# A change to a kernel

A Trainium2 kernel in raw Bass. Each change is traced through the code before it is run; then its result is given, and at the end why.

## The inputs

From the reference program:

~~~python
D_MODEL = 1024
BATCH = 1
SEQ = 512
DEPTH = 2
N_A = DEPTH // 2
N_B = DEPTH - N_A
N_VRES = max(N_A - 1, 0)
HEAD_DIM = 64
N_HEADS = D_MODEL // HEAD_DIM
D_FF = 4 * D_MODEL
DECAY_LORA = 64
AAA_LORA = 64
MV_LORA = 32
GATE_LORA = 160
Q_BLOCK = 128
N_MOD = 6
NORM_EPS = 1e-6
GN_EPS = 64e-5
L2_EPS = 1e-12
DEPTH_2 = 1
DN_HEADS = 8
DN_HEAD_DIM = 128
DN_WIDTH = DN_HEADS * DN_HEAD_DIM
CONV_K = 5
CHUNK = 64
MLA_HEADS = 8
Q_LORA = 512
KV_LORA = 256
NOPE_DIM = 128
ROPE_DIM = 64
V_DIM = 128
QK_DIM = NOPE_DIM + ROPE_DIM
MLA_WIDTH = MLA_HEADS * V_DIM
ROPE_THETA = 10000.0
N_EXPERTS = 16
CAPACITY_FACTOR = 2
D_EXPERT = 1024
N_BRANCHES = 2
EPS = 1e-6
IN_SPLITS = (3 * DN_WIDTH,
             DN_WIDTH,
             2 * DN_HEADS,
             2 * DN_HEADS,
             Q_LORA,
             KV_LORA,
             ROPE_DIM,
             N_BRANCHES * D_MODEL)
N_IN = sum(IN_SPLITS)
_drawn_inputs = setup_inputs
def setup_inputs(seed=0):
    out = dict(first_inputs(seed))
    for name, value in second_inputs(seed + 1).items():
        if name != "x":
            out[name + "_2"] = value
    return out
def setup_inputs(seed=0):
    import zlib
    import numpy as np
    out = dict(_drawn_inputs(seed))
    spreads = {}
    factors = {'rw_w1': 8.0,
     'rw_w2': 8.0,
     'rw_kk': 5.01,
     'rw_ka': 4.448,
     'rw_lnw': 4.926,
     'rw_lnb': 8.0,
     'kv_norm_g': 8.0,
     'kv_mod_b': 8.0,
     'kv_kg': 8.0,
     'fx_qg': 8.0,
     'final_g': 2.766,
     'b_mod_2': 3.941,
     'g_mix_2': 5.59,
     'a_log_2': 2.767,
     'dn_o_gain_2': 7.481,
     'q_gain_2': 8.0,
     'w_uq_2': 4.487,
     'kv_gain_2': 8.0,
     'g_ffn_2': 4.936}
    for name, (base, spread) in spreads.items():
        noise = np.random.default_rng([zlib.crc32(name.encode()), seed]).standard_normal(out[name].shape)
        drawn = base * np.exp(spread * noise) if base else spread * noise
        out[name] = __import__('jax').numpy.asarray(drawn.astype(out[name].dtype))
    for name, factor in factors.items():
        out[name] = (out[name] * factor).astype(out[name].dtype)
    return out
~~~

## The kernel

This version passes the check below. Parts that the changes do not touch are left out, as marked.

~~~python
import numpy as np
from contextlib import ExitStack
import concourse.bass as bass
from concourse import mybir
F32 = mybir.dt.float32
I32 = mybir.dt.int32
ALU = mybir.AluOpType
ACT = mybir.ActivationFunctionType
AX = mybir.AxisListType.X
P = 128
T = 512
D = 1024
KT = 8
EXPM05 = float(np.exp(-0.5))
MUL, ADD, SUB = ALU.mult, ALU.add, ALU.subtract
COPY, SQUARE, EXP, LN = ACT.Copy, ACT.Square, ACT.Exp, ACT.Ln
# ... lines 17 to 25 left out
        assert self.known or key not in self.at, key
# ... lines 27 to 33 left out
        key = key if isinstance(key, tuple) else (key,)
# ... lines 35 to 40 left out
class Engine:
    def __init__(self, e):
        self.e, self.passed = e, {}
    def wait_ge(self, sem, value):
        if value > self.passed.get(id(sem), 0):
            self.passed[id(sem)] = value
            self.e.wait_ge(sem, value)
    def tt(self, o, x, y, op):
        return self.e.tensor_tensor(o, x, y, op)
    def ts(self, o, x, s1, s2, op0, op1):
        return self.e.tensor_scalar(o, x, s1, s2, op0, op1) if op1 is not None else self.e.tensor_scalar(o, x, s1, None, op0)
    def stt(self, o, x, s, y, op0, op1, **kw):
        return self.e.scalar_tensor_tensor(out=o, in0=x, scalar=s, in1=y, op0=op0, op1=op1, **kw)
    def mm(self, o, l, r, start, stop):
        return self.e.matmul(o, l, r, start=start, stop=stop, skip_group_check=True)
    def tr(self, o, i, ident):
        return self.e.transpose(o, i, ident)
    def act(self, o, i, func, scale=1.0, bias=0.0, accum=None):
        if accum is not None:
            return self.e.activation(o, i, func, bias=bias, scale=scale, accum_out=accum)
        return self.e.activation(o, i, func, bias=bias, scale=scale)
    def ln_exp(self):
        self.e.preload_act_table_set("natural_log_exp_and_others")
    def dma(self, o, i):
        return self.e.dma_start(o, i)
def woven(*streams):
    live = list(streams)
    while live:
        for s in list(live):
            if next(s, StopIteration) is StopIteration:
                live.remove(s)
def run(stream):
    for _ in stream:
        pass
def chain(*streams):
    for s in streams:
        yield from s
def idle(n):
    for _ in range(n):
        yield
# ... lines 81 to 93 left out
def consts():
# ... lines 95 to 110 left out
    half = np.zeros((128, 1024))
# ... lines 112 to 121 left out
    both = lambda lower, upper: np.where(up, upper, lower)
    out["d_incl"] = (i // 64 == j // 64) & both(j <= i, j >= i)
    out["d_low"], out["d_high"] = np.broadcast_to(j < 64, (128, 128)), np.broadcast_to(j >= 64, (128, 128))
    out["d_tri"] = np.concatenate([both(jj <= ii, jj >= ii), -1.0 * both(jj < ii, jj > ii)], axis=1)
    out["d_neg"] = np.concatenate([np.where(both(jj <= ii, jj >= ii), 0.0, -1e30), np.zeros((128, 64))], axis=1)
    above0 = (jj == ii) | ((jj // 2 == ii // 2) & (jj > ii))
    out["d_eye"] = np.concatenate([jj == ii, both(below0, above0)], axis=1)
    turned = [np.tile(m[:64].T, (2, 1)) for m in lev64]
    for n in range(0, 6, 2):
        out[f"d_lev{n}"] = np.concatenate([both(lev64[q], turned[q]) for q in (n, n + 1)], axis=1)
# ... lines 132 to 137 left out
    return {n: k for k, n in enumerate(names)}, arr, half[:16].astype(np.float32)
# ... lines 139 to 149 left out
        before, self.held[k] = self.held[k], key
        self.count[k] += 16 * parts
        self.at[key] = (k, self.count[k])
        return k, before
    def __getitem__(self, key):
        return self.at.get(key, (0, 0))
def rows128(w):
    return w.rearrange("(k p) n -> p k n", p=P)
def program(nc, a, out):
    ctx = ExitStack()
    with ctx:
        def sb(name, cols, dt=F32):
            return ctx.enter_context(nc.sbuf_tensor(name, [P, cols], dt))
        def new_sem(name):
# ... lines 164 to 170 stand in the diff
        BK = [ctx.enter_context(nc.psum_tensor(f"bank{i}", [P, 512], F32)) for i in range(8)]
        X = sb("X", 4096)
        H = sb("H", 4096)
        W = sb("W", NS * 2048)
        NCON = CON["r_mask"] * 128
        con = sb("con", NCON)
        cols = sb("cols", NCOL)
        mods = sb("mods", 48 * 3 + 16 + 64)
        ARENA = 28608
        A = sb("A", ARENA)
        SM = sb("SM", 3072)
        cact = sb("cact", 32)
        xpark = nc.dram_tensor("xpark", (P, 4096), F32, kind="Internal").ap()
        def kt(v, k=KT):
            return v.rearrange("p (k t) -> p k t", k=k)
        x3, h3 = kt(X[:, :]), kt(H[:, :])
        def C(name, n=128):
            k = CON[name] * 128
            return con[:, k:k + n]
        def col(name, k=0, n=1):
            o, w = COL[name]
            return cols[:, o + k:o + k + n]
        class Carve:
            def __init__(self, at=0):
                self.at = at
            def __call__(self, n):
                self.at += n
                assert self.at <= ARENA, self.at
                return A[:, self.at - n:self.at]
# ... lines 200 to 204 left out
        def load(sp, key, *parts):
# ... lines 206 to 210 left out
            for off, rows, shape, src in parts:
                sp.dma(wv(k, off, rows, shape), src).then_inc(ring.sems[k], 16)
# ... lines 213 to 217 left out
        def sp_start(sp):
            sp.dma(con[:, :], a["const"][:, 0:NCON]).then_inc(s_in, 16)
            sp.dma(cols[:, :], a["cols"]).then_inc(s_in, 16)
            sp.dma(xtok, a["x"].rearrange("(t p) d -> p t d", p=P)).then_inc(s_x, 16)
        def pe_start(pe):
            pe.wait_ge(s_in, 32)
            pe.wait_ge(s_x, 16)
# ... lines 225 to 230 left out
        def ac_start(ac):
            ac.wait_ge(s_in, 32)
            for k in range(KT):
                ac.wait_ge(s_pe, npe["x", k])
                ac.act(x3[:, k, :], BK[k % 4][:, :], COPY).then_inc(s_ac, nac("x", k))
            ac.act(cact[:, 16:24], col("c", 0, 8), ACT.Sigmoid).then_inc(s_ac, nac("sig", 0))
            ac.act(cact[:, 24:32], col("c_2", 0, 8), ACT.Sigmoid).then_inc(s_ac, nac("sig", 1))
        def dv_start(dv):
            dv.wait_ge(s_in, 32)
            for i, name in enumerate(("c", "c_2")):
                dv.wait_ge(s_ac, nac["sig", i])
                dv.tt(cact[:, 8 * i:8 * i + 8], col(name, 0, 8), cact[:, 16 + 8 * i:24 + 8 * i], MUL).then_inc(s_dv, ndv("c", i))
        def sp_mod(sp, key, w, n, on_pe=()):
# ... lines 244 to 251 left out
        def dv_mod(dv, key, o, n, cc, bias, bc, on_pe=()):
# ... lines 253 to 275 left out
            dv.tt(o, BK[bc][:, 0:n // 128], bias, ADD).then_inc(s_dv, ndv("mod", key))
            yield
        def pe_mod(pe, key, n, cc, bc, on_pe=(), after=None):
# ... lines 279 to 310 left out
        def ac_mod(ac, key, on_pe):
            for i, g in enumerate(on_pe):
# ... lines 313 to 315 left out
                ac.act(rowp[0:1, :], BK[4 + g % 2][0:1, :], COPY).then_inc(s_ac, nac("rowp", key, g))
# ... lines 317 to 327 left out
        EPS = mods[:, 223:224]
        def ac_squares(ac, key, k):
# ... lines 330 to 332 left out
            ac.act(SQA if k == 0 else sqb[:, (k % 2) * 512:(k % 2) * 512 + 512], x3[:, k, :], SQUARE).then_inc(s_ac, nac("sq", key, k))
# ... lines 334 to 338 left out
        def pe_squares(pe, key, b):
# ... lines 340 to 342 left out
            pe.mm(BK[b][:, :], C("ones"), sqb[:, 512:1024], False, True).then_inc(s_pe, npe("ss", key))
        def ac_rstd(ac, key, b):
            ac.ln_exp()
            ac.wait_ge(s_pe, npe["ss", key])
            ac.act(rstd, BK[b][:, :], LN, scale=1.0 / D, bias=EPS).then_inc(s_ac, nac())
            ac.wait_ge(s_ac, nac.n)
            ac.act(rstd, rstd, EXP, scale=-0.5).then_inc(s_ac, nac("rstd", key))
# ... lines 350 to 357 left out
        def ac_ss(ac, key, src, nk, o):
            for k in range(0, nk, 2):
# ... lines 360 to 362 left out
                ac.act(sqb[:, 0:512], src[:, k, :], SQUARE).then_inc(s_ac, nac("sq", key, k))
            ac.ln_exp()
            ac.wait_ge(s_dv, ndv["var", key])
            ac.act(o, o, LN).then_inc(s_ac, nac())
            ac.wait_ge(s_ac, nac.n)
            ac.act(o, o, EXP, scale=-0.5).then_inc(s_ac, nac("rstd", key))
# ... lines 369 to 381 left out
        def ac_normed(ac, key, o3, gain, sh):
            for k in range(KT):
                ac.wait_ge(s_dv, ndv["nx", key, k])
                ac.act(o3[:, k, :], o3[:, k, :], ACT.Identity, scale=gain[:, k:k + 1], bias=sh[:, k:k + 1]).then_inc(s_ac, nac("nm", key, k))
# ... lines 386 to 390 left out
        def dv_norm(dv, key, g, sc):
            dv_gain(dv, gs, g, sc)
            dv.wait_ge(s_ac, nac["rstd", key])
            for k in range(KT):
                dv.tt(h3[:, k, :], x3[:, k, :], rstd, MUL).then_inc(s_dv, ndv("nx", key, k))
        def sp_proj(sp, key, w, nk, n, width=256):
            for n0 in range(0, n, width):
                wd = min(width, n - n0)
                load(sp, ("pj", key, n0), (0, (0, P), (nk, wd), rows128(w[:, n0:n0 + wd])))
                for c in range(0, wd, 128):
                    yield
        def pe_proj(pe, key, src3, nk, n, banks, emptied, normed=None, width=256):
            j = 0
            for n0 in range(0, n, width):
                wd = min(width, n - n0)
                lk = ("pj", key, n0)
                k, there = ring[lk]
                pe.wait_ge(ring.sems[k], there)
                v = wv(k, 0, (0, P), (nk, wd))
                for c in range(0, wd, 128):
                    cw = min(128, wd - c)
                    b = banks[j % len(banks)]
                    if j >= len(banks):
                        pe.wait_ge(*emptied(j - len(banks)))
                    for kk in range(nk):
                        if j == 0 and normed is not None:
                            pe.wait_ge(s_ac, nac["nm", normed, kk])
                        m = pe.mm(BK[b][0:cw, :], v[:, kk, c:c + cw], src3[:, kk, :], kk == 0, kk == nk - 1)
                    if c + 128 >= wd:
                        npe.mark_next("free", *lk)
                    m.then_inc(s_pe, npe("pj", key, j))
                    j += 1
                    yield
        def dv_residual(dv, key, gate, n=KT):
            for j in range(n):
                dv.wait_ge(s_pe, npe["pj", key, j])
                dv.stt(x3[:, j, :], BK[j % 2][:, :], gate[:, j:j + 1], x3[:, j, :], MUL, ADD).then_inc(s_dv, ndv("res", key, j))
        cv = Carve()
# ... lines 429 to 507 left out
        cv = Carve(3 * 4096 + 512 + 1024)
# ... lines 509 to 522 left out
        half = [slice(0, 64), slice(64, 128)]
# ... lines 524 to 647 left out
                dv.e.tensor_tensor_scan(Lb[:, s], C("ones", 64), Lw[:, s], 0.0, ADD, ADD).then_inc(s_dv, ndv())
# ... lines 649 to 819 left out
                dv.e.tensor_copy(TT, bank8(x)).then_inc(s_dv, ndv("tt", ct, lev))
# ... lines 821 to 866 left out
        def ac_chain(ac, ct):
            for c in range(8):
                ac.wait_ge(s_pe, npe["xs", ct, c])
                ac.act(XS, BK[6][:, 0:64], COPY).then_inc(s_ac, nac("xs", ct, c))
# ... lines 871 to 876 left out
                ac.act(UU, BK[6][:, 64:128], COPY).then_inc(s_ac, nac("uu", ct, c))
# ... lines 878 to 901 left out
        def pe_post(pe, ct, left):
# ... lines 903 to 906 left out
            pe.mm(BK[3][:, :], C("blk"), Yb, True, True).then_inc(s_pe, npe("mean", ct))
# ... lines 908 to 911 left out
            pe.mm(BK[3][:, :], C("blk"), t2, True, True).then_inc(s_pe, npe("yvar", ct))
# ... lines 913 to 922 left out
        def ac_post(ac, ct):
# ... lines 924 to 926 left out
            ac.act(Yb, BK[7][:, :], COPY).then_inc(s_ac, nac("y", ct))
            yield from idle(4)
            ac.wait_ge(s_dv, ndv["yc", ct])
            ac.act(t2, Yb, SQUARE).then_inc(s_ac, nac("ysq", ct))
# ... lines 931 to 933 left out
            ac.act(t2, t2, LN).then_inc(s_ac, nac())
            ac.wait_ge(s_ac, nac.n)
            ac.act(t2, t2, EXP, scale=-0.5).then_inc(s_ac, nac("yr", ct))
            yield from idle(3)
            ac.wait_ge(s_dv, ndv["yn", ct])
            ac.act(Yb, Yb, ACT.Identity, scale=col("rw_lnw", ct), bias=col("rw_lnb", ct)).then_inc(s_ac, nac("yl", ct))
            yield from idle(13)
        def dv_post(dv, ct):
            yield from idle(3)
            dv.wait_ge(s_pe, npe["mean", ct])
            dv.stt(Yb, BK[3][:, :], -1.0 / 64, Yb, MUL, ADD).then_inc(s_dv, ndv("yc", ct))
# ... lines 945 to 962 left out
        def sp_rwkv(sp):
# ... lines 964 to 970 left out
            sp.wait_ge(s_dv, ndv["bo", 7])
            sp.dma(X[:, :], xpark).then_inc(s_park, 16)
# ... lines 973 to 982 left out
        def gp_rwkv(gp):
            gp.e.memset(EPS, 1e-6).then_inc(s_gp, ngp("eps"))
# ... lines 985 to 987 left out
        def dv_rwkv(dv):
# ... lines 989 to 994 left out
            dv.wait_ge(s_park, 32)
# ... lines 996 to 1002 left out
        def sp_mlp(sp, l, *streams):
            def both():
# ... lines 1005 to 1010 left out
        def pe_mlp(pe, l, *streams):
            pe_squares(pe, "mlp" + l, 7)
            def both():
                yield from pe_proj(pe, "up" + l, h3, KT, 4096, (0, 1, 2, 3), lambda j: (s_ac, nac["up", l, j]), normed="mlp" + l)
                for g in range(4):
                    bs = ((0, 1), (2, 3))[g % 2]
                    for kg in range(4):
                        lk = ("dn", l, g, kg)
# ... lines 1019 to 1021 left out
                        for c in range(2):
                            if kg == 0 and g >= 2:
                                pe.wait_ge(s_dv, ndv["res", "dn" + l, 2 * g - 4 + c])
                            elif kg == 0:
                                pe.wait_ge(s_ac, nac["up", l, 28 + 2 * g + c])
                            for kk in range(8):
                                if g == 0 and c == 0:
                                    pe.wait_ge(s_gp, ngp["sq", l, kg * 8 + kk])
                                m = pe.mm(BK[bs[c]][:, :], v[:, kk, c * 128:c * 128 + 128], hid[:, kg * 8 + kk, :],
# ... lines 1031 to 1033 left out
                            m.then_inc(s_pe, npe("dn", l, g, kg, c))
                        yield
            woven(both(), *streams)
        def ac_mlp(ac, l, sh):
            ac_norm(ac, "mlp" + l, sh)
            for j in range(32):
                ac.wait_ge(s_pe, npe["pj", "up" + l, j])
# ... lines 1041 to 1046 left out
        def dv_mlp(dv, l, g, mod, *streams):
            dv_norm(dv, "mlp" + l, g, mod[:, 32:40])
            dv.ts(g1, mod[:, 40:48], 1.0, None, ADD, None).then_inc(s_dv, ndv("g1", "mlp" + l))
            dv.wait_ge(s_dv, ndv.n)
            def both():
                yield from idle(32)
                for g_ in range(4):
                    yield from idle(4)
                    for c in range(2):
                        j = 2 * g_ + c
                        dv.wait_ge(s_pe, npe["dn", l, g_, 3, c])
                        m = dv.stt(x3[:, j, :], BK[((0, 1), (2, 3))[g_ % 2][c]][:, :], g1[:, j:j + 1], x3[:, j, :], MUL, ADD)
# ... lines 1059 to 1076 stand in the diff
        def sp_tok(sp, key, w, n):
            for n0 in range(0, n, 512):
                for hf in range(2):
                    load(sp, ("tk", key, n0, hf), (0, (0, P), (4, 512), rows128(w[hf * 512:hf * 512 + 512, n0:n0 + 512])))
        def pe_tok(pe, key, src3, n, banks, emptied):
            i = 0
            for n0 in range(0, n, 512):
                sl = [ring["tk", key, n0, hf] for hf in range(2)]
                for t in range(4):
                    if i >= len(banks):
                        pe.wait_ge(*emptied(i - len(banks)))
                    for k in range(8):
                        s, there = sl[k // 4]
                        pe.wait_ge(ring.sems[s], there)
                        m = pe.mm(BK[banks[t % len(banks)]][:, :], src3[:, k, t * 128:t * 128 + 128], wv(s, 0, (0, P), (4, 512))[:, k % 4, :], k == 0, k == 7)
# ... lines 1092 to 1095 left out
                    i += 1
        def sp_small(sp, key, w, n):
            load(sp, ("sm", key), (0, (0, P), (8, n), rows128(w)))
        def pe_small(pe, key, n, b):
            k, there = ring["sm", key]
            pe.wait_ge(ring.sems[k], there)
            v = wv(k, 0, (0, P), (8, n))
            for t in range(4):
                for kk in range(8):
                    m = pe.mm(BK[b][:, t * n:t * n + n], h3[:, kk, t * 128:t * 128 + 128], v[:, kk, :], kk == 0, kk == 7)
            npe.mark_next("free", "sm", key)
# ... lines 1107 to 1178 stand in the diff
            ac.wait_ge(s_dv, ndv["fa"])
            ac.act(FE, FA, ACT.Abs).then_inc(s_ac, nac())
            ac.wait_ge(s_ac, nac.n)
# ... lines 1182 to 1202 stand in the diff
            dv.wait_ge(s_dv, ndv.n)
# ... lines 1204 to 1312 stand in the diff
        step8 = lambda v: v.rearrange("p (s h) -> p s h", s=8)
        BE, GG2, GCs, EG, NEG, EKS, BEK, TA, TB = [step8(cv(64)) for _ in range(9)]
        EGL = [step8(cv(64)) for _ in range(2)]
        win = a["w_in_2"]
        ea = mods[:, 185:201]
        QKs = [pair8(cv(1024)) for _ in range(3)]
        DNRs = [pair8(cv(1024)) for _ in range(2)]
        tok8 = lambda v: v.rearrange("p (s d) -> p s d", s=8)
        VTs, KTs, OOs = [[tok8(cv(1024)) for _ in range(2)] for _ in range(3)]
        DTTs = [c8(cv(512)) for _ in range(2)]
        DT, DA = c8(cv(512)), c8(cv(512))
# ... lines 1324 to 1326 left out
        RWs = [[cv(512) for _ in range(3)] for _ in range(2)]
        SSs = [[cv(128) for _ in range(2)] for _ in range(2)]
        XS2, U2 = cv(128), cv(128)
        PB = SM[:, 0:516]
        RF = Carve(ARENA - 2560)
        R1_, SQG = RF(512), RF(512)
        sq2 = [RF(512) for _ in range(2)]
        V2_ = RF(512)
        ggs = mods[:, 209:217]
        cw = col("conv_w_2", 0, 120).rearrange("p (c j) -> p c j", c=24)
        def dcon(name, off=0, rows=slice(0, P)):
            k = CON[name] * 128 + off
            return con[rows, k:k + 64]
        def dover8(name, off=0):
            return dcon(name, off).unsqueeze(1).broadcast_to([P, 8, 64])
# ... lines 1342 to 1345 left out
        def pe_gates(pe):
            pe_squares(pe, "final1", 7)
            pe.wait_ge(s_gp, ngp["sumg", 6])
            pe.mm(BK[5][:, :], C("ones"), SQG, True, False)
            pe.wait_ge(s_ac, nac["sqg", 7])
            pe.mm(BK[5][:, :], C("ones"), sq2[1], False, True).then_inc(s_pe, npe("ssg"))
            for kk in range(8):
                pe.wait_ge(s_ac, nac["nm", "mix2", kk])
            k, there = ring["sm", "ba"]
# ... lines 1355 to 1363 left out
            m.then_inc(s_pe, npe("sm", "ba"))
# ... lines 1365 to 1369 left out
        def ac_gates(ac):
            for k in range(KT):
# ... lines 1372 to 1374 left out
                ac.act(SQG if k == 0 else sq2[k % 2], x3[:, k, :], SQUARE, scale=col("final_g", k)).then_inc(s_ac, nac("sqg", k))
            ac.ln_exp()
            ac.wait_ge(s_pe, npe["ss", "final1"])
            ac.act(R1_, BK[7][:, :], LN, scale=1.0 / D, bias=EPS).then_inc(s_ac, nac())
            ac.wait_ge(s_ac, nac.n)
            ac.act(rstd, R1_, EXP, scale=-1.0).then_inc(s_ac, nac("inv1"))
            ac.wait_ge(s_ac, nac.n)
            ac.act(R1_, R1_, EXP, scale=-0.5).then_inc(s_ac, nac("r1"))
            ac.wait_ge(s_dv, ndv["v2"])
            ac.act(V2_, V2_, LN, bias=EPS).then_inc(s_ac, nac())
            ac.wait_ge(s_ac, nac.n)
            ac.act(V2_, V2_, EXP, scale=-0.5).then_inc(s_ac, nac("r2"))
            for k in range(KT):
                ac.wait_ge(s_dv, ndv["nx", "mix2", k])
                ac.act(h3[:, k, :], h3[:, k, :], ACT.Identity, bias=mod2[:, k:k + 1]).then_inc(s_ac, nac("nm", "mix2", k))
            ba = BK[4][:, 0:128].rearrange("p (s i h) -> p s i h", s=8, i=2)
            ac.act(ea, col("a_log_2", 0, 16), EXP).then_inc(s_ac, nac("ea"))
# ... lines 1392 to 1394 left out
            ac.act(TB, TB, EXP, scale=-1.0).then_inc(s_ac, nac())
            ac.wait_ge(s_ac, nac.n)
            ac.act(TB, TB, LN, bias=1.0).then_inc(s_ac, nac("tb"))
            ac.wait_ge(s_pe, npe["gc"])
            gc = BK[5][:, 0:256].rearrange("p (n s h) -> p n s h", n=4, s=8)
            ac.act(GCs, gc[:, 0, :, :], COPY).then_inc(s_ac, nac("gcs"))
            for n in range(2):
                ac.act(EGL[n], gc[:, 2 + n, :, :], EXP).then_inc(s_ac, nac() if n == 0 else nac("egl"))
            ac.wait_ge(s_dv, ndv["eks"])
            ac.act(EKS, EKS, EXP).then_inc(s_ac, nac("eks"))
            ac.wait_ge(s_ac, nac["gcs"])
            ac.act(EG, GCs, EXP).then_inc(s_ac, nac("eg"))
            ac.act(BE, ba[:, :, 0, :], ACT.Sigmoid).then_inc(s_ac, nac("be"))
        def dv_gates(dv):
            dv_gain(dv, ggs, col("g_mix_2", 0, 8), mod2[:, 8:16])
            dv.wait_ge(s_dv, ndv.n)
            dv.tt(ggs, ggs, col("final_g", 0, 8), MUL).then_inc(s_dv, ndv())
            dv.wait_ge(s_ac, nac["inv1"])
            dv.wait_ge(s_pe, npe["ssg"])
            dv.stt(V2_, BK[5][:, :], 1.0 / D, rstd, MUL, MUL).then_inc(s_dv, ndv("v2"))
# ... lines 1415 to 1418 left out
            for k in range(KT):
                dv.stt(h3[:, k, :], x3[:, k, :], ggs[:, k:k + 1], rstd, MUL, MUL).then_inc(s_dv, ndv("nx", "mix2", k))
            ba = BK[4][:, 0:128].rearrange("p (s i h) -> p s i h", s=8, i=2)
            dv.wait_ge(s_pe, npe["sm", "ba"])
            per_half = lambda v, n, h: v[h, 8 * n:8 * n + 8].unsqueeze(1).broadcast_to([64, 8, 8])
            for n, h in enumerate(half):
                dv.tt(TA[h, :, :], ba[h, :, 1, :], per_half(col("dt_bias_2", 0, 16), n, h), ADD).then_inc(s_dv, ndv() if n == 0 else ndv("ta"))
            dv.wait_ge(s_ac, nac["tb"])
            dv.wait_ge(s_dv, ndv.n)
            dv.stt(TA, TA, 0.0, TB, ALU.max, ADD).then_inc(s_dv, ndv())
            dv.wait_ge(s_dv, ndv.n)
            for n, h in enumerate(half):
                dv.stt(GG2[h, :, :], TA[h, :, :], -1.0, per_half(ea, n, h), MUL, MUL).then_inc(s_dv, ndv() if n == 0 else ndv("gg"))
            dv.wait_ge(s_ac, nac["egl"])
            dv.tt(EKS, BK[5][:, 64:128].rearrange("p (s h) -> p s h", s=8), GCs, SUB).then_inc(s_dv, ndv("eks"))
# ... lines 1434 to 1436 left out
        def gp_gates(gp):
# ... lines 1438 to 1446 left out
            for k in range(KT):
# ... lines 1448 to 1450 left out
                gp.ts(x3[:, k, :], x3[:, k, :], col("final_g", k), None, MUL, None).then_inc(s_gp, ngp("xf", k))
# ... lines 1452 to 1469 left out
        def ac_dfetch(ac, hd):
            for i in range(3):
# ... lines 1472 to 1479 left out
                ac.act(PB[:, 2:514], BK[0][:, :], COPY).then_inc(s_ac, nac("dq", hd, i))
# ... lines 1481 to 1500 left out
        def pe_dprep(pe, hd, left):
            RW = RWs[hd % 2]
            yield from idle(3)
            pe.wait_ge(s_gp, ngp["dg", hd])
            pe.wait_ge(*left[1])
            pe.mm(BK[1][:, :], C("blk"), DG_, True, True).then_inc(s_pe, npe("dg", hd))
# ... lines 1507 to 1510 left out
            pe.mm(BK[2][:, :], C("ones"), RW[0], True, True).then_inc(s_pe, npe("dss", hd, 0))
# ... lines 1512 to 1515 left out
            pe.mm(BK[1][:, :], C("ones"), RW[1], True, True).then_inc(s_pe, npe("dss", hd, 1))
            left[1] = (s_dv, ndv["dvar", hd, 1])
            yield from idle(27)
        def gp_dprep(gp, hd):
            if hd:
                gp.wait_ge(s_pe, npe["dg", hd - 1])
            else:
                gp.wait_ge(s_dv, ndv["gates"])
            gp.tt(DG_, per_chunk(GG2[:, :, hd]), dover8("d_tri"), MUL).then_inc(s_gp, ngp("dg", hd))
# ... lines 1525 to 1533 left out
        def ac_dprep(ac, hd):
# ... lines 1535 to 1539 left out
            for i, dst in enumerate((QK[:, :, 1, :], QK[:, :, 0, :])):
                ac.wait_ge(s_dv, ndv["conv", hd, i])
                ac.act(dst, c8(RW[i]), ACT.Silu).then_inc(s_ac, nac("dsi", hd, i))
# ... lines 1543 to 1545 left out
            for i in range(2):
                ac.wait_ge(s_ac, nac["dsi", hd, i])
                ac.act(c8(RW[i]), QK[:, :, 1 - i, :], SQUARE).then_inc(s_ac, nac("dsq", hd, i))
# ... lines 1549 to 1554 left out
            ac.act(E_, E_, EXP).then_inc(s_ac, nac("de", hd))
            yield
            yield
            for i in range(2):
                ac.wait_ge(s_dv, ndv["dvar", hd, i])
                ac.act(RW[i], RW[i], LN).then_inc(s_ac, nac("dln", hd, i))
            for i in range(2):
                ac.wait_ge(s_ac, nac["dln", hd, i])
                ac.act(RW[i], RW[i], EXP, scale=-0.5).then_inc(s_ac, nac("dr", hd, i))
            yield from idle(25)
        def dv_dprep(dv, hd):
            RW, QK = RWs[hd % 2], QKs[hd % 3]
            yield from idle(4)
            dv.wait_ge(s_pe, npe["dg", hd])
            if hd:
                dv.wait_ge(s_gp, ngp["eb", hd - 1])
            dv.tt(E_, bank8(1), per_chunk(GCs[:, :, hd]), SUB).then_inc(s_dv, ndv("dge", hd))
# ... lines 1572 to 1865 left out
        cv = Carve(4096)
# ... lines 1867 to 2015 left out
        def pe_lat(pe, par):
            Qn, Qr, Kn, Vh, _, S, PT, sm_, DG = lw_[par]
            p3 = kt(PT, 4)
# ... lines 2019 to 2072 left out
        def ac_lat(ac, par):
            Qn, Qr, Kn, Vh, _, S, PT, sm_, DG = lw_[par]
            p3 = kt(PT, 4)
# ... lines 2076 to 2105 left out
        def dv_lat(dv, par):
            Qn, Qr, Kn, Vh, _, S, PT, sm_, DG = lw_[par]
# ... lines 2108 to 2129 left out
        cv = Carve()
# ... lines 2131 to 2322 left out
        def ac_moe(ac):
# ... lines 2324 to 2328 left out
            def normed(k):
# ... lines 2330 to 2535 left out
        def _(eng):
            sync_program(Engine(eng))
        @block.scalar
        def _(eng):
            scalar_program(Engine(eng))
        @block.vector
        def _(eng):
            vector_program(Engine(eng))
        @block.gpsimd
        def _(eng):
            pool_program(Engine(eng))
        @block.tensor
        def _(eng):
# ... lines 2549 to 2576 left out
    return np.ascontiguousarray(np.concatenate(out, axis=1))
# ... lines 2578 to 2598 left out
~~~

## The check

Each version is built for the chip and then run in the instruction-level simulator with its race detector on. The run must end, and the outputs must be finite and agree with the reference within bounds. A version can fail by a data race, a semaphore race, a deadlock, NaN or inf, wrong values, a read of memory that it has not written, or a refusal by the build. The simulator fills memory that was never written with NaN and refuses most reads of bytes that still belong to an earlier tile.

## Change 1, to the kernel above

~~~diff
--- before.py
+++ after.py
@@ -164,7 +164,7 @@
             return ctx.enter_context(nc.semaphore(name))
         s_pe, s_dv, s_ac, s_gp = new_sem("pe_done"), new_sem("dve_done"), new_sem("act_done"), new_sem("pool_done")
         npe, ndv, nac, ngp = Count(), Count(), Count(), Count()
-        s_in, s_x, s_park, s_pos, s_out = [new_sem(n) for n in ("s_in", "s_x", "s_park", "s_pos", "s_out")]
+        s_in, s_x, s_park, s_pos, s_gate, s_out = [new_sem(n) for n in ("s_in", "s_x", "s_park", "s_pos", "s_gate", "s_out")]
         NS, MORE = 5, 10
         ring = Ring([new_sem(f"w{k}_landed") for k in range(NS + MORE)], NS)
         more = []
@@ -1059,18 +1059,21 @@
                         m.then_inc(s_dv, ndv("res", "dn" + l, j))
             woven(both(), *streams)
         cv = Carve()
-        KK_, VV_, QQ_, GG_ = [cv(4096) for _ in range(4)]
-        kT, qT, gT = [kt(v) for v in (KK_, QQ_, GG_)]
-        vt = VV_.rearrange("p (t d) -> p t d", t=4)
-        LF, FT, FA, FE = [cv(64) for _ in range(4)]
+        KZ, VV_, QZ = cv(8192), cv(4096), cv(8192)
+        HQ = cv(4096)
+        kz, qz = [v.rearrange("p (h t) -> p h t", h=16) for v in (KZ, QZ)]
+        vt, hq3 = VV_.rearrange("p (t d) -> p t d", t=4), kt(HQ)
+        gT = h3
+        NF = cv(512)[0:16, :]
+        LF, FA, FE = [cv(64) for _ in range(3)]
+        nbs = [cv(512) for _ in range(2)]
         v3 = lambda v: v.rearrange("p (t h) -> p t h", t=4)
-        lf3, ft3 = v3(LF), v3(FT)
-        dg = [H[:, 2048 + 128 * n:2176 + 128 * n] for n in range(4)]
-        work = [[cv(512), cv(512), cv(2048), cv(16), dg[n]] if n < 2 else
-                [SM[:, 1024 * n - 2048:1024 * n - 1536], SM[:, 1024 * n - 1536:1024 * n - 1024], cv(2048), cv(16), dg[n]] for n in range(4)]
-        nbs = [cv(512), SM[:, 2560:3072]]
+        lf3 = v3(LF)
+        Eu = [HQ[:, 512 * n:512 * n + 512] for n in range(4)]
+        PTu = [HQ[:, 2048 + 512 * n:2560 + 512 * n] for n in range(4)]
+        DGu = [[cv(128) for _ in range(2)] for _ in range(4)]
+        smu = [cv(8) for _ in range(4)]
         qgain, gsq = mods[:, 184:185], mods[:, 209:217]
-        hq3 = kt(Carve(16640)(4096))
         cuml = con[:, CON["incl"] * 128:CON["incl"] * 128 + 512]
         def bc4(v):
             return v.unsqueeze(1).broadcast_to([P, 4, 16])
@@ -1107,72 +1110,118 @@
             m.then_inc(s_pe, npe("sm", key))
         def pe_headnorm(pe, key, j):
             pe.wait_ge(s_ac, nac["hsq", key, j])
-            if j:
-                pe.wait_ge(s_dv, ndv["hvar", key, j - 1])
             pe.mm(BK[3][:, :], C("blk"), nbs[j % 2], True, True).then_inc(s_pe, npe("hss", key, j))
         def pe_headproj(pe, key, src3, normed):
             j = 0
-            for _ in pe_proj(pe, key, src3, KT, D, (0, 1, 2), lambda j: (s_ac, nac["h", key, j]), normed=normed):
+            for _ in pe_proj(pe, key, src3, KT, D, (0, 1, 2), lambda j: (s_dv, ndv["hn", key, j]), normed=normed):
                 if j:
                     pe_headnorm(pe, key, j - 1)
                 j += 1
             pe_headnorm(pe, key, 7)
-        def ac_headproj(ac, key, dst3):
+        def ac_headproj(ac, key):
             for j in range(9):
                 if j:
                     nb = nbs[(j - 1) % 2]
-                    ac.wait_ge(s_dv, ndv["hvar", key, j - 1])
-                    ac.act(nb, nb, LN).then_inc(s_ac, nac())
+                    ac.wait_ge(s_pe, npe["hss", key, j - 1])
+                    ac.act(nb, BK[3][:, :], LN, scale=1.0 / 64, bias=EPS).then_inc(s_ac, nac())
                     ac.wait_ge(s_ac, nac.n)
                     ac.act(nb, nb, EXP, scale=-0.5).then_inc(s_ac, nac("hr", key, j - 1))
                 if j < 8:
                     ac.wait_ge(s_pe, npe["pj", key, j])
-                    ac.act(dst3[:, j, :], BK[j % 3][:, :], COPY).then_inc(s_ac, nac("h", key, j))
-                    ac.wait_ge(s_ac, nac.n)
                     if j >= 2:
                         ac.wait_ge(s_dv, ndv["hn", key, j - 2])
-                    ac.act(nbs[j % 2], dst3[:, j, :], SQUARE).then_inc(s_ac, nac("hsq", key, j))
-        def dv_headproj(dv, key, dst3, gain):
+                    ac.act(nbs[j % 2], BK[j % 3][:, :], SQUARE).then_inc(s_ac, nac("hsq", key, j))
+        def dv_headproj(dv, key, dst, gain):
             for j in range(8):
-                dv.wait_ge(s_pe, npe["hss", key, j])
-                dv.ts(nbs[j % 2], BK[3][:, :], 1.0 / 64, 1e-6, MUL, ADD).then_inc(s_dv, ndv("hvar", key, j))
                 dv.wait_ge(s_ac, nac["hr", key, j])
-                dv.stt(dst3[:, j, :], dst3[:, j, :], gain, nbs[j % 2], MUL, MUL).then_inc(s_dv, ndv("hn", key, j))
+                for i, h in enumerate(half):
+                    m = dv.stt(dst[h, 2 * j + i, :], BK[j % 3][h, :], gain[h, :], nbs[j % 2][h, :], MUL, MUL)
+                    m.then_inc(s_dv, ndv() if i == 0 else ndv("hn", key, j))
+        UNITS = [(ct, u) for ct in range(8) for u in (((0, 3, 0),), ((1, 3, 0),), ((0, 2, 0), (0, 0, 384)), ((1, 2, 0), (1, 0, 384)), ((0, 1, 0), (1, 1, 256)))]
+        NU = len(UNITS)
         def sp_fox(sp):
             run(sp_proj(sp, "k", a["kv_w"][:, 0:1024], KT, D))
             sp_tok(sp, "v", a["kv_w"][:, 1024:2048], D)
             sp_small(sp, "f", a["kv_w"][:, 2048:2064], 16)
+            run(sp_proj(sp, "og", a["fx_wqg"][:, 1024:2048], KT, D))
+            sp.wait_ge(s_ac, nac["nf"])
+            sp.wait_ge(s_gp, ngp["kz"])
+            for hd in range(16):
+                r = 64 - 64 * (hd % 2)
+                sp.dma(kz[r:r + 1, hd, :], NF[hd:hd + 1, :]).then_inc(s_gate, 16)
             run(sp_proj(sp, "q", a["fx_wqg"][:, 0:1024], KT, D))
-            run(sp_proj(sp, "og", a["fx_wqg"][:, 1024:2048], KT, D))
             run(sp_proj(sp, "wo1", a["fx_wo"], KT, D))
         def pe_fox(pe):
             pe_squares(pe, "kv", 7)
             pe_headproj(pe, "k", h3, "kv")
             for j in (5, 6, 7):
-                pe.wait_ge(s_ac, nac["h", "k", j])
-            pe.wait_ge(s_dv, ndv["hvar", "k", 7])
+                pe.wait_ge(s_dv, ndv["hn", "k", j])
             pe_tok(pe, "v", h3, D, (0, 1, 2, 3), lambda i: (s_ac, nac["v1", i]))
             pe_small(pe, "f", 16, 4)
-            pe.wait_ge(s_dv, ndv["lf"])
-            for t in range(4):
-                for j in range(t + 1):
-                    m = pe.mm(BK[5][:, 16 * t:16 * t + 16], C("incl") if j == t else C("ones"), lf3[:, j, :], j == 0, j == t)
-            m.then_inc(s_pe, npe("F"))
+            pe.wait_ge(s_ac, nac["v1", 6])
+            for j, _ in enumerate(pe_proj(pe, "og", hq3, KT, D, (0, 1, 2), lambda j: (s_ac, nac["og", j]), normed="mix1")):
+                if j == 2:
+                    pe.wait_ge(s_dv, ndv["lf"])
+                    for i in range(4):
+                        m = pe.mm(BK[5][0:16, 128 * i:512], lf3[:, i, :], cuml[:, 0:512 - 128 * i], i == 0, i == 3)
+                    m.then_inc(s_pe, npe("F"))
+            pe.wait_ge(s_ac, nac["og", 7])
             pe.wait_ge(s_ac, nac["v1", 7])
             pe_headproj(pe, "q", hq3, "mix1")
-            pe.wait_ge(s_ac, nac["h", "q", 7])
-            pe.wait_ge(s_dv, ndv["hvar", "q", 7])
-            run(pe_proj(pe, "og", hq3, KT, D, (0, 1, 2), lambda j: (s_ac, nac["og", j])))
-            pe.wait_ge(s_ac, nac["og", 7])
-            pe.wait_ge(s_dv, ndv["hn", "q", 7])
-            woven(*[chain(idle(n), pe_heads1(pe, n)) for n in range(4)])
-            for n in range(4):
-                pe.wait_ge(s_dv, ndv["o1", n, 3])
+            pe.wait_ge(s_dv, ndv["hn", "k", 7])
+            pe.wait_ge(s_gp, ngp["qz"])
+            pe.wait_ge(s_gate, 256)
+            for n in range(-2, NU + 1):
+                if n + 2 < NU:
+                    pe_score(pe, n + 2)
+                if 0 <= n < NU:
+                    pe_weights(pe, n)
+                if n >= 1:
+                    pe_values(pe, n - 1)
+            pe.wait_ge(s_dv, ndv["o1", 7])
             run(pe_proj(pe, "wo1", gT, KT, D, (0, 1), lambda j: (s_dv, ndv["res", "wo1", j])))
+        def pe_score(pe, n):
+            ct, subs = UNITS[n]
+            b = BK[(n + 2) % 3]
+            pe.wait_ge(s_dv, ndv["hn", "q", max(ct, min(n + 5, 7))])
+            if n >= 3:
+                pe.wait_ge(s_ac, nac["eu", n - 3])
+            for h, qt, o in subs:
+                hd, w = 2 * ct + h, 128 * qt + 128
+                pe.mm(b[:, o:o + w], qz[:, hd, qt * 128:qt * 128 + 128], kz[:, hd, 0:w], True, False)
+                m = pe.mm(b[:, o + w - 128:o + w], C("ident"), C("neg"), False, True)
+            m.then_inc(s_pe, npe("su", n))
+        def pe_weights(pe, n):
+            ct, subs = UNITS[n]
+            b = BK[3 + n % 2]
+            pe.wait_ge(s_dv, ndv["dg", n, "u"])
+            if n >= 2:
+                pe.wait_ge(s_ac, nac["pu", n - 2])
+            for i, (h, qt, o) in enumerate(subs):
+                for k in range(qt + 1):
+                    c = slice(o + 128 * k, o + 128 * k + 128)
+                    m = pe.mm(b[:, c], Eu[n % 4][:, c], DGu[n % 4][i], True, True)
+            m.then_inc(s_pe, npe("tu", n))
+        def pe_values(pe, n):
+            ct, subs = UNITS[n]
+            if n % 5 in (0, 2):
+                return
+            if n % 5 == 1 and ct >= 2:
+                pe.wait_ge(s_dv, ndv["o1", ct - 2])
+            pe.wait_ge(s_ac, nac["pu", n])
+            both = [(PTu[n % 4], s) for s in subs] if n % 5 == 4 else [(PTu[(n - 1) % 4], s) for s in UNITS[n - 1][1]] + [(PTu[n % 4], s) for s in subs]
+            for q in sorted({s[1] for _, s in both}):
+                for k in range(q + 1):
+                    for pt, (h, qt, o) in both:
+                        if qt == q:
+                            hd = 2 * ct + h
+                            m = pe.mm(BK[6 + ct % 2][half[h], qt * 128:qt * 128 + 128], vt[:, k, hd * 64:hd * 64 + 64],
+                                      pt[:, o + 128 * k:o + 128 * k + 128], k == 0, k == qt)
+            m.then_inc(s_pe, npe("ou", n))
         def ac_fox(ac, sh):
             ac_norm(ac, "kv", modk[:, 0:8])
             ac_normed(ac, "mix1", hq3, gsq, sh)
-            ac_headproj(ac, "k", kT)
+            ac_headproj(ac, "k")
             for i in range(8):
                 ac.wait_ge(s_pe, npe["tk", "v", i])
                 ac.act(vt[:, i % 4, i // 4 * 512:i // 4 * 512 + 512], BK[i % 4][:, :], COPY).then_inc(s_ac, nac("v1", i))
@@ -1182,21 +1231,38 @@
             ac.act(FE, FE, EXP, scale=-1.0).then_inc(s_ac, nac())
             ac.wait_ge(s_ac, nac.n)
             ac.act(FE, FE, LN, bias=1.0).then_inc(s_ac, nac("fe"))
-            ac.wait_ge(s_pe, npe["F"])
-            ac.act(FT, BK[5][:, 0:64], COPY).then_inc(s_ac, nac("ft"))
-            ac.ln_exp()
-            ac_headproj(ac, "q", qT)
             for j in range(8):
                 ac.wait_ge(s_pe, npe["pj", "og", j])
                 ac.act(gT[:, j, :], BK[j % 3][:, :], ACT.Sigmoid).then_inc(s_ac, nac("og", j))
-            woven(*[chain(idle(n), ac_heads1(ac, n)) for n in range(4)])
+                if j == 3:
+                    ac.wait_ge(s_pe, npe["F"])
+                    ac.act(NF, BK[5][0:16, :], COPY, scale=-1.0).then_inc(s_ac, nac("nf"))
+            ac.ln_exp()
+            ac_headproj(ac, "q")
+            for n in range(-2, NU):
+                if n + 2 < NU:
+                    ac_exp(ac, n + 2)
+                if n >= 0:
+                    ac.wait_ge(s_pe, npe["tu", n])
+                    if n >= 4:
+                        ac.wait_ge(s_pe, npe["ou", n - 4 if (n - 4) % 5 in (1, 3, 4) else n - 3])
+                    ac.act(PTu[n % 4], BK[3 + n % 2][:, :], COPY).then_inc(s_ac, nac("pu", n))
+        def ac_exp(ac, n):
+            ct, subs = UNITS[n]
+            if n >= 4:
+                ac.wait_ge(s_pe, npe["tu", n - 4])
+            for i, (h, qt, o) in enumerate(subs):
+                w = 128 * qt + 128
+                ac.wait_ge(s_dv, ndv["mu", n, i])
+                m = ac.act(Eu[n % 4][:, o:o + w], BK[(n + 2) % 3][:, o:o + w], EXP, bias=smu[n % 4][:, 4 * i:4 * i + 1], accum=smu[n % 4][:, 4 * i + 1:4 * i + 2])
+                m.then_inc(s_ac, nac("eu", n) if i == len(subs) - 1 else nac())
         def dv_fox(dv):
             dv_norm(dv, "kv", col("kv_norm_g", 0, 8), modk[:, 8:16])
             dv_gain(dv, gsq, col("norm_mix_g1", 0, 8), mod1[:, 8:16])
             for k in range(KT):
                 dv.tt(hq3[:, k, :], x3[:, k, :], rstd, MUL).then_inc(s_dv, ndv("nx", "mix1", k))
             dv.ts(qgain, col("fx_qg"), 0.125, None, MUL, None).then_inc(s_dv, ndv())
-            dv_headproj(dv, "k", kT, col("kv_kg"))
+            dv_headproj(dv, "k", kz, col("kv_kg"))
             dv.wait_ge(s_pe, npe["sm", "f"])
             dv.tt(v3(FA), v3(BK[4][:, 0:64]), bc4(col("kv_fb", 0, 16)), ADD).then_inc(s_dv, ndv("fa"))
             dv.wait_ge(s_ac, nac["fe"])
@@ -1204,109 +1270,51 @@
             dv.ts(FA, FA, 0.0, None, ALU.min, None).then_inc(s_dv, ndv())
             dv.wait_ge(s_dv, ndv.n)
             dv.tt(LF, FA, FE, SUB).then_inc(s_dv, ndv("lf"))
-            dv.wait_ge(s_ac, nac["v1", 7])
-            dv_headproj(dv, "q", qT, qgain)
-            dv.wait_ge(s_ac, nac["og", 7])
-            woven(*[chain(idle(n), dv_heads1(dv, n)) for n in range(4)])
+            dv_headproj(dv, "q", qz, qgain)
+            for n in range(-2, NU + 2):
+                if 0 <= n + 1 < NU:
+                    dv_diagonal(dv, n + 1)
+                if n + 2 < NU:
+                    dv_max(dv, n + 2)
+                if n >= 2 and (n - 2) % 5 == 4:
+                    ct = (n - 2) // 5
+                    dv.wait_ge(s_pe, npe["ou", n - 2])
+                    dv.tt(gT[:, ct, :], BK[6 + ct % 2][:, :], gT[:, ct, :], MUL).then_inc(s_dv, ndv("o1", ct))
             dv.ts(g1, mod1[:, 16:24], 1.0, None, ADD, None).then_inc(s_dv, ndv("g1", "wo1"))
             dv.wait_ge(s_dv, ndv.n)
             dv_residual(dv, "wo1", g1)
-        QZ = [H[:, 512 * n:512 * n + 512] for n in range(4)]
+        def dv_max(dv, n):
+            ct, subs = UNITS[n]
+            dv.wait_ge(s_pe, npe["su", n])
+            if n >= 4:
+                dv.wait_ge(s_dv, ndv["dg", n - 4, "u"])
+            for i, (h, qt, o) in enumerate(subs):
+                m = dv.e.tensor_reduce(smu[n % 4][:, 4 * i:4 * i + 1], BK[(n + 2) % 3][:, o:o + 128 * qt + 128], AX, ALU.max, negate=True)
+                m.then_inc(s_dv, ndv("mu", n, i))
+        def dv_diagonal(dv, n):
+            ct, subs = UNITS[n]
+            s = smu[n % 4]
+            dv.wait_ge(s_ac, nac["eu", n])
+            for i in range(len(subs)):
+                dv.e.reciprocal(s[:, 4 * i + 2:4 * i + 3], s[:, 4 * i + 1:4 * i + 2]).then_inc(s_dv, ndv())
+            dv.wait_ge(s_dv, ndv.n)
+            if n >= 4:
+                dv.wait_ge(s_pe, npe["tu", n - 4])
+            for i in range(len(subs)):
+                m = dv.ts(DGu[n % 4][i], C("ident"), s[:, 4 * i + 2:4 * i + 3], None, MUL, None)
+                m.then_inc(s_dv, ndv("dg", n, "u") if i == len(subs) - 1 else ndv())
         def gp_fox(gp):
             gp_squares(gp, "kv")
-            gp.wait_ge(s_pe, npe["sm", "f"])
-            for n in range(4):
+            gp.wait_ge(s_pe, npe["dn", "0", 3, 3, 1])
+            gp.wait_ge(s_gp, ngp.n)
+            for i, h in enumerate((half[1], half[0])):
+                m = gp.e.memset(kz[h, i:16:2, :], 0.0)
+                m.then_inc(s_gp, ngp() if i == 0 else ngp("kz"))
                 gp.wait_ge(s_gp, ngp.n)
-                gp.e.memset(QZ[n][64 - 64 * (n % 2):128 - 64 * (n % 2), :], 0.0).then_inc(s_gp, ngp("qz", n))
-        def pe_heads1(pe, n):
-            par, bs, bo = n % 2, 2 * n, 2 * n + 1
-            Fb, S, PT, sm_, DG = work[n]
-            p3 = kt(PT, 4)
-            qz = QZ[n]
-            hp = slice(64 * par, 64 * par + 64)
-            pe.wait_ge(s_gp, ngp["qz", n])
-            for i, ct in enumerate(range(n // 2, 8, 2)):
-                hd = 2 * ct + par
-                pe.wait_ge(s_ac, nac["ft"])
-                if i:
-                    pe.wait_ge(s_dv, ndv["o1", n, i - 1])
-                for j in range(4):
-                    m = pe.mm(BK[bo][:, 128 * j:512], lf3[:, j, hd:hd + 1].broadcast_to([P, 128]), cuml[:, 0:512 - 128 * j], j == 0, j == 3)
-                m.then_inc(s_pe, npe("Fb", n, i))
-                yield
-                pe.wait_ge(s_dv, ndv["qz", n, i])
-                for qt in range(4):
-                    w = (qt + 1) * 128
-                    if qt:
-                        pe.wait_ge(s_dv, ndv["s1", n, i, qt - 1])
-                    pe.mm(BK[bs][:, 0:w], qz[:, qt * 128:qt * 128 + 128], kT[:, ct, 0:w], True, False)
-                    pe.mm(BK[bs][:, w - 128:w], C("ident"), C("neg"), False, True).then_inc(s_pe, npe("s1", n, i, qt))
-                    yield
-                    yield
-                    pe.wait_ge(s_dv, ndv["dg1", n, i, qt])
-                    pe.wait_ge(s_ac, nac["p1", n, i, qt - 1] if qt else nac["Fb", n, i])
-                    for k in range(qt + 1):
-                        m = pe.mm(BK[bo][:, k * 128:k * 128 + 128], S[:, k * 128:k * 128 + 128], DG, True, True)
-                    m.then_inc(s_pe, npe("p1", n, i, qt))
-                    yield
-                pe.wait_ge(s_ac, nac["p1", n, i, 3])
-                for k in range(4):
-                    m = pe.mm(BK[bo][hp, k * 128:512], vt[:, k, hd * 64:hd * 64 + 64], p3[:, k, k * 128:512], k == 0, k == 3)
-                m.then_inc(s_pe, npe("o1", n, i))
-                yield
-        def ac_heads1(ac, n):
-            par, bs, bo = n % 2, 2 * n, 2 * n + 1
-            Fb, S, PT, sm_, DG = work[n]
-            p3 = kt(PT, 4)
-            for i in range(4):
-                ac.wait_ge(s_pe, npe["Fb", n, i])
-                ac.act(Fb, BK[bo][:, :], COPY).then_inc(s_ac, nac("Fb", n, i))
-                yield
-                for qt in range(4):
-                    w = (qt + 1) * 128
-                    yield
-                    ac.wait_ge(s_dv, ndv["mx1", n, i, qt])
-                    ac.act(S[:, 0:w], S[:, 0:w], EXP, bias=sm_[:, 1:2], accum=sm_[:, 2:3]).then_inc(s_ac, nac("e1", n, i, qt))
-                    yield
-                    ac.wait_ge(s_pe, npe["p1", n, i, qt])
-                    m = ac.act(p3[:, 0:qt + 1, qt * 128:qt * 128 + 128], kt(BK[bo][:, 0:w], qt + 1), COPY)
-                    m.then_inc(s_ac, nac("p1", n, i, qt))
-                    yield
-                yield
-        def dv_heads1(dv, n):
-            par, bs, bo = n % 2, 2 * n, 2 * n + 1
-            Fb, S, PT, sm_, DG = work[n]
-            qz = QZ[n]
-            hp = slice(64 * par, 64 * par + 64)
-            for i, ct in enumerate(range(n // 2, 8, 2)):
-                hd = 2 * ct + par
-                if i:
-                    dv.wait_ge(s_pe, npe["o1", n, i - 1])
-                dv.wait_ge(s_pe, npe["pj", "og", 7])
-                dv.wait_ge(s_dv, ndv["hn", "q", 7])
-                dv.e.tensor_copy(qz[hp, :], qT[hp, ct, :]).then_inc(s_dv, ndv("qz", n, i))
-                yield
-                for qt in range(4):
-                    w = (qt + 1) * 128
-                    dv.wait_ge(s_pe, npe["s1", n, i, qt])
-                    if qt:
-                        dv.wait_ge(s_pe, npe["p1", n, i, qt - 1])
-                    dv.wait_ge(s_ac, nac["Fb", n, i])
-                    dv.wait_ge(s_ac, nac["ft"])
-                    m = dv.stt(S[:, 0:w], Fb[:, 0:w], ft3[:, qt, hd:hd + 1], BK[bs][:, 0:w], SUB, SUB, reverse1=True)
-                    m.then_inc(s_dv, ndv("s1", n, i, qt))
-                    dv.wait_ge(s_dv, ndv.n)
-                    dv.e.tensor_reduce(sm_[:, 1:2], S[:, 0:w], AX, ALU.max, negate=True).then_inc(s_dv, ndv("mx1", n, i, qt))
-                    yield
-                    dv.wait_ge(s_ac, nac["e1", n, i, qt])
-                    dv.e.reciprocal(sm_[:, 3:4], sm_[:, 2:3]).then_inc(s_dv, ndv())
-                    dv.wait_ge(s_dv, ndv.n)
-                    dv.ts(DG, C("ident"), sm_[:, 3:4], None, MUL, None).then_inc(s_dv, ndv("dg1", n, i, qt))
-                    yield
-                    yield
-                dv.wait_ge(s_pe, npe["o1", n, i])
-                dv.tt(gT[hp, ct, :], BK[bo][hp, :], gT[hp, ct, :], MUL).then_inc(s_dv, ndv("o1", n, i))
-                yield
+            for i, h in enumerate((half[1], half[0])):
+                m = gp.e.memset(qz[h, i:16:2, :], 1.0)
+                m.then_inc(s_gp, ngp() if i == 0 else ngp("qz"))
+                gp.wait_ge(s_gp, ngp.n)
         cv = Carve()
         OD = cv(4096)
         od3 = kt(OD)
~~~

### Trace

1. Hunks in order.
   - Semaphores: `s_gate` is added.
   - Arena: `KZ` 0–8192, `VV_` –12288, `QZ` –20480, `HQ` –24576, `NF` –25088, `LF/FA/FE` –25280, `nbs` –26304, `DGu` –27328, `smu` –27360. `gT` moves to `h3`. `Eu` and `PTu` lie over `HQ`.
   - Head projection: the PSUM-to-SBUF copy and `hvar` go. ACT squares the bank, and DVE writes halves of `kz`/`qz`.
   - SP: `og` before `q`, with 16 gate-row DMAs between.
   - PE: F becomes a [16, 512] row block in bank 5. Forty units use banks 0–2 (scores), 3–4 (weights) and 6–7 (values).
   - ACT, DVE, Pool: `ac_exp`, `dv_max`, `dv_diagonal` and the memsets replace `heads1`.

2. Space: 27360 columns against `ARENA = 28608` leaves 1248 columns, or 4992 bytes. The byte sum is 109440 of 114432, so the assertion holds. What previously occupied 20480–24576 is decided by left-out lines.

3. Does the new score equal the old one? For even heads `kz[half[1]]` is memset to 0 and row 64 receives `NF[hd]`. `qz[half[1]]` is 1.0. The other 64 rows therefore add exactly -F[s]. The omitted F[t] is constant along a softmax row. Odd heads use row 0 of the lower half. For F, `lf3[:, i, :]` against `cuml[:, 0:512-128*i]` writes columns 128i..511, and i == 0 starts all 512. The arithmetic holds.

4. Are the gate rows ordered? SP waits for `nac["nf"]` and `ngp["kz"]`. Sixteen DMAs of 16 give 256, and PE waits for `s_gate, 256`, the full total, so no partial count can satisfy it. Pool waits for `npe["dn", "0", 3, 3, 1]` before its memsets, so `hid` has been read. The call that supplies "0" is not printed.

5. Head projection, bank 3. PE no longer waits for `hvar`. Headnorm j waits for `hsq j`. ACT issues that after LN j-1 has read bank 3 and after `ac.wait_ge(s_ac, nac.n)`, so this overwrite is closed. For j = 3, the projection writes bank 0 after `hn 0`, which follows `hr 0` and hence square 0. `nbs[0]` at j = 2 waits for `hn 0`. For j = 7, `hss 7` follows the last projection. The `k`-to-`v` transition waits for `hn` 5, 6, 7, which also closes LN 7 on bank 3.

6. Does the `og` order deadlock? PE issues og 0, 1, 2, then waits for `lf`. `lf` needs `fe`, which ACT issues before its og loop. ACT waits for `F` only at j = 3, and PE issues F before og 3. `gT` overwrites H only after `pj og j`. PE matmuls complete in program order, so k, v and f have already read H. No cycle.

7. Score banks. Unit 0 uses bank 2 and waits for `hn q 5`; unit 1 uses bank 0 and waits for 6; unit 2 uses bank 1 and waits for 7. Unit 3 returns to bank 2 and waits for `eu 0`. Unit 39 uses bank 2 and waits for `eu 36`. In unit 2, sub 0 fills 0:384 with its mask before sub 1's start clears the bank's bits. Data stays, and sub 0 has no further accumulation. That is sound.

8. Weights and values. Unit 0 takes bank 3 after score 2 has waited for `hn q 7`. Unit 2 returns there after `pu 0`. `PTu[0]` at unit 4 waits for `ou 1`, since 0 % 5 is 0, and PE issued values 1 in its loop 2. In the value groups, the two heads sit in different quadrants, and each q finishes before the next starts. Unit 11 waits for `o1` of ct 0 before reusing bank 6. The last `o1` 7 follows `ou 39`. The loops advance without a cycle.

9. What do DVE and ACT do in one score bank? `dv_max` emits, for each sub, `tensor_reduce(... BK[(n + 2) % 3][:, o:o + 128 * qt + 128] ...)` with its own `ndv("mu", n, i)`. `ac_exp` waits inside its loop, `ac.wait_ge(s_dv, ndv["mu", n, i])`, then reads that same bank. For units 0 and 1 there is one sub, and the order is complete.

10. Run unit 2: subs `((0, 2, 0), (0, 0, 384))`, bank (2+2)%3 = 1. DVE reduces columns 0:384 and posts `mu 2,0`. DVE then reduces columns 384:512 of bank 1. ACT, released by `mu 2,0` alone, reads columns 0:384 of bank 1 through EXP. Nothing orders DVE's second reduce against ACT's first exp. Both cover all 128 partitions.

11. Could another wait close it? ACT's preceding waits are `tu n-4` and the `pu` waits, all for earlier units. DVE has no wait between the two reduces. `mu 2,1` is awaited only before ACT's second exp. Unit 3 repeats this in bank 2, and unit 4 in bank 0, with halves 0:256 and 256:512. Three of every five units carry it, 24 of 40. The PSUM page of the Trainium skill says two engines on one bank and quadrant at once collide, reads against reads included, disjoint columns too, and that colliding readers mostly get wrong data. By contrast, `dv_gates` waits for `nac["egl"]`, ACT's last read of bank 5, before reading that bank.

12. Remaining places. `smu` at unit 4 waits for `dg 0`, which followed `eu 0`. `DGu` waits for `tu n-4`, and the reciprocal is followed by `dv.wait_ge(s_dv, ndv.n)`. `Eu` at unit 4 waits for `tu 0`. Its first write over `hq3` follows `mu 0`, hence `su 0`, hence every q matmul. `wo1` in bank 0 follows `o1` 7 and so all exps. These close.

13. Weighing: values, counts and progress hold on the printed lines. The one open pair is DVE's second reduce and ACT's first exp in a two-sub unit, first met at unit 2. The release of ACT while DVE is about to read the same bank makes overlap likely. The remaining doubt is whether the detector counts two reads as a bank conflict. The forecast is a PSUM bank conflict.

Verdict before the run: it fails with a data race (chance of passing: 42 in 100).

### Result

The version failed with a data race.

~~~text
PsumBankConflict: PSUM bank conflict (core 0): Activation READ(bank1) and the earlier DVE READ(bank1) both use PSUM bank 1, partitions 0-31, and nothing orders them: the earlier instruction is DVE instruction #718 and engine Activation is only synchronized with DVE instructions through #717.
Prior Instruction I-4821 : DVE TensorReduce out=[dt.float32@A_set+27348:[[28608, 128], [1, 1]]] in=[dt.float32@bank1_set+384:[[512, 128], [1, 128]]] op=AluOpType.max axis=AxisListType.X negate=True  update:S[dve_done]++1
Current Instruction I-1906 : ACT Activation wait:S[dve_done]>=717 out=[dt.float32@A_set+21504:[[28608, 128], [1, 384]], dt.float32@A_set+27345:[[28608, 128], [1, 1]]] in=[dt.float32@bank1_set:[[512, 128], [1, 384]], dt.float32@A_set+27344:[[28608, 128], [1, 1]], 1, 0] func=ActivationFunctionType.Exp  update:S[act_done]++1
~~~

## Trying a fix

Step 10 found this. Unit 2's second `tensor_reduce` (`bank1_set+384`) is DVE instruction #718; ACT's first exp waits only for `dve_done` 717, which is `mu` 2,0. A repair can make the first exp wait for the unit's last `mu`. No other printed bank has this gap.

~~~diff
--- before.py
+++ after.py
@@ -1252,7 +1252,7 @@
             if n >= 4:
                 ac.wait_ge(s_pe, npe["tu", n - 4])
+            ac.wait_ge(s_dv, ndv["mu", n, len(subs) - 1])
             for i, (h, qt, o) in enumerate(subs):
                 w = 128 * qt + 128
-                ac.wait_ge(s_dv, ndv["mu", n, i])
                 m = ac.act(Eu[n % 4][:, o:o + w], BK[(n + 2) % 3][:, o:o + w], EXP, bias=smu[n % 4][:, 4 * i:4 * i + 1], accum=smu[n % 4][:, 4 * i + 1:4 * i + 2])
                 m.then_inc(s_ac, nac("eu", n) if i == len(subs) - 1 else nac())
~~~

The last `mu` covers both reduces, so neither exp can meet a DVE read in the score bank. DVE has no wait on ACT between the two reduces, so the moved wait adds no cycle, and no count or space total changes. Reuse of the bank already waits for `eu`. The remaining risk is a second fault in a later unit or in the reused arena, where left-out lines decide; it is moderate. Chance of passing: 79 in 100.

The patched version passed the check.

The run confirms that waiting for the unit's last `mu` clears the fault and leaves none that the check sees; the patched version was not run on a chip. The patch cures the fault and gives up only the overlap of a unit's first exp with its second reduce. The try's "No other printed bank has this gap" is false: units 3 and 4 had it in banks 2 and 0, and the same line mends them.

## Why change 1 failed

The deciding rule is in the PSUM page of the Trainium skill: two engines may not be in one bank and quadrant at once, reads included. It measured ScalarE with VectorE reads at disjoint columns: an error and mostly wrong data, so a chip would be harmed when the two overlap. Before the change only DVE read the score bank `BK[bs]`, and the EXP read `S` in SBUF, which DVE had written from that bank. This kernel on a chip: not run.

The trace in hindsight. The forecast was right, and step 10 decided it. Step 11 has one false phrase: "ACT's preceding waits are `tu n-4` and the `pu` waits". ACT posts `pu`; its printed waits before the weight copies are for `tu` and `ou`. At unit 2 neither applies, since `n >= 4` fails and `ac_exp(ac, 2)` comes before the first copy; only the `mu` waits stand there. The finding is unaffected. Step 13's doubt, whether two reads count as a conflict, is settled by the message. The arena sum (27360 of 28608 columns) and the 24 of 40 units recount correctly. Steps 2 and 4 left the earlier use of the arena and the caller of "0" to unprinted lines; the patched version passed, so neither hid a fault that the check sees.

To carry over. When a change packs several pieces of work into the same quadrants of one PSUM bank and posts a semaphore count for each piece, check that every access by one engine is ordered against every access by the other, even when both engines only read disjoint columns. Here that means waiting for the unit's last count. Accesses in different quadrants of a bank do not collide.
